# A change to a kernel

A Trainium2 kernel in raw Bass. Each change is traced through the code before it is run; then its result is given, and at the end why.

## The inputs

From the reference program:

~~~python
D_MODEL = 1024
BATCH = 1
SEQ = 512
DEPTH = 2
DEC_BATCH = 1
DEC_SEQ = 64
PAST_LEN = 128
CHUNK = 64
LEFT_CHUNKS = 8
BAND_PAST = LEFT_CHUNKS * CHUNK
BAND = BAND_PAST + CHUNK
N_HEADS = 16
HEAD_DIM = D_MODEL // N_HEADS
REL_CLIP = 128
N_REL = 2 * REL_CLIP + 1
CONV_WIDTH = 31
CONV_STATE = CONV_WIDTH - 1
N_GROUPS = 4
EXPERTS_PER_GROUP = 8
N_EXPERTS = N_GROUPS * EXPERTS_PER_GROUP
TOP_K_IN_GROUP = 2
D_EXPERT = D_MODEL // 4
N_MIXERS = 2
N_ATTN_LAYERS = (DEPTH + 1) // 2
N_CONV_LAYERS = DEPTH // 2
RMS_EPS = 1e-6
LN_EPS = 1e-5
KV_KEEP = min(BAND_PAST, PAST_LEN)
kernel_name = 'streaming_chunkattn_conformerconv_hmoe'
_drawn_inputs = setup_inputs
def setup_inputs(seed: int = 0) -> dict:
    key = jax.random.key(seed)
    ks = jax.random.split(key, 26)
    f32 = jnp.float32
    D = D_MODEL
    A, C, L = N_ATTN_LAYERS, N_CONV_LAYERS, DEPTH
    def nrm(k, shape, scale):
        return jax.random.normal(k, shape, f32) * scale
    return {
        'x_prompt': nrm(ks[0], (BATCH, SEQ, D), 1.0),
        'x_sample': nrm(ks[1], (DEC_BATCH, DEC_SEQ, D), 1.0),
        'cache_attn_k': nrm(ks[2], (A, DEC_BATCH, KV_KEEP, N_HEADS, HEAD_DIM), 1.0),
        'cache_attn_v': nrm(ks[3], (A, DEC_BATCH, KV_KEEP, N_HEADS, HEAD_DIM), 1.0),
        'cache_conv': nrm(ks[4], (C, DEC_BATCH, CONV_STATE, D), 0.5),
        'norm_mix': 1.0 + nrm(ks[5], (L, D), 0.05),
        'norm_ffn': 1.0 + nrm(ks[6], (L, D), 0.05),
        'norm_final': 1.0 + nrm(ks[7], (D,), 0.05),
        'w_qkv': nrm(ks[8], (A, D, 3 * D), D ** -0.5),
        'w_o': nrm(ks[9], (A, D, D), D ** -0.5),
        'rel_table': nrm(ks[10], (A, N_HEADS, N_REL), 0.5),
        'w_pw1': nrm(ks[11], (C, D, 2 * D), D ** -0.5),
        'b_pw1': nrm(ks[12], (C, 2 * D), 0.02),
        'w_dw': nrm(ks[13], (C, CONV_WIDTH, D), CONV_WIDTH ** -0.5),
        'b_dw': nrm(ks[14], (C, D), 0.02),
        'ln_g': 1.0 + nrm(ks[15], (C, D), 0.05),
        'ln_b': nrm(ks[16], (C, D), 0.02),
        'w_pw2': nrm(ks[17], (C, D, D), D ** -0.5),
        'b_pw2': nrm(ks[18], (C, D), 0.02),
        'w_group': nrm(ks[19], (L, D, N_GROUPS), D ** -0.5),
        'b_group': nrm(ks[20], (L, N_GROUPS), 0.01),
        'w_router': nrm(ks[21], (L, D, N_EXPERTS), D ** -0.5),
        'b_router': nrm(ks[22], (L, N_EXPERTS), 0.01),
        'w_gate': nrm(ks[23], (L, N_EXPERTS, D, D_EXPERT), D ** -0.5),
        'w_up': nrm(ks[24], (L, N_EXPERTS, D, D_EXPERT), D ** -0.5),
        'w_down': nrm(ks[25], (L, N_EXPERTS, D_EXPERT, D), D_EXPERT ** -0.5),
    }
def setup_inputs(seed=0):
    import zlib
    import numpy as np
    out = dict(_drawn_inputs(seed))
    spreads = {}
    factors = {'ln_b': 2.939}
    for name, (base, spread) in spreads.items():
        noise = np.random.default_rng([zlib.crc32(name.encode()), seed]).standard_normal(out[name].shape)
        drawn = base * np.exp(spread * noise) if base else spread * noise
        out[name] = __import__('jax').numpy.asarray(drawn.astype(out[name].dtype))
    for name, factor in factors.items():
        out[name] = (out[name] * factor).astype(out[name].dtype)
    return out
~~~

## The kernel

This version passes the check below. Parts that the changes do not touch are left out, as marked.

~~~python
from contextlib import ExitStack
import concourse.bass as bass
from concourse import mybir
F32 = mybir.dt.float32
I32 = mybir.dt.int32
ALU = mybir.AluOpType
ACT = mybir.ActivationFunctionType
AX = mybir.AxisListType
P = 128
ROWS64 = 64
BIG = 3.0e38
class Steps:
    def __init__(self, engine, sem):
        self.engine, self.sem, self.base, self.count = engine, sem, 0, 0
# ... lines 15 to 28 left out
def encoder(nc, x_prompt, x_sample, cache_attn_k, cache_attn_v, cache_conv,
# ... lines 30 to 34 left out
    DEC = x_sample.shape[1]
    TOKENS = SEQ + DEC
    TILES = SEQ // P + 1
    rows = [P] * (TILES - 1) + [DEC]
    C = D // P
# ... lines 40 to 45 left out
    GROUPS = w_group.shape[2]
    EXPERTS = w_router.shape[2]
    PER_GROUP = EXPERTS // GROUPS
# ... lines 49 to 57 left out
    RC = GROUPS + EXPERTS
# ... lines 59 to 67 left out
    with ExitStack() as ctx:
# ... lines 69 to 72 left out
        psum = ctx.enter_context(nc.psum_tensor("bank", [P, 8, 512], F32))
        bank = [psum[:, i, :] for i in range(8)]
# ... lines 75 to 90 left out
        router_w = sb("router_w", [P, C, RC])
        router_b = sb("router_b", [P, RC])
        logits = sb("logits", [P, TILES, RC])
# ... lines 94 to 98 left out
        pen = sb("pen", [P, GROUPS])
        held = sb("held", [P, 2, EXPERTS])
        hot = sb("hot", [P, 2, TILES, EXPERTS])
        picked = sb("picked", [P, TILES, EXPERTS])
        before = sb("before", [P, TILES, EXPERTS])
        tok = sb("tok", [P, 11, TILES])
        gexp = sb("gexp", [P, TILES, GROUPS])
        down_iota = sb("down_iota", [P, EXPERTS])
# ... lines 107 to 166 left out
        part = cut(ring[:, 0, :], [W3, W3] + [TOKENS + DEC, KCOLS, (TILES + 1) * P] * 2 + [2 * SEQ])
# ... lines 168 to 172 left out
        part = cut(ring[:, 1, :], [C * D, HEADS * WIN])
# ... lines 174 to 177 left out
        part = cut(work[:], [PROBS * 2 * SEQ, 2 * 2 * P, 2 * P, EXT + 1])
# ... lines 179 to 186 left out
        part = cut(work[:], [D, D, D, D, FE, FE, FE, D])
# ... lines 188 to 193 left out
        part = cut(work[:], [2 * C * P, 2 * C * P, SPAN, SPAN, TOKENS])
# ... lines 195 to 205 left out
        part = cut(rest, [C * NV, C * STATE, NV, NV, C * 2 * STATE] + [OUTS] * 4)
# ... lines 207 to 227 left out
        dve_steps = sem("dve_steps"); act_steps = sem("act_steps"); pool_steps = sem("pool_steps")
# ... lines 229 to 235 left out
        proj_mm = sem("proj_mm"); proj_ev = sem("proj_ev")
        route_mm = sem("route_mm"); gates_max = sem("gates_max"); gates_exp = sem("gates_exp"); picks = sem("picks"); ranks = sem("ranks"); summed = sem("summed")
        routed = sem("routed"); ranked = sem("ranked"); placed = sem("placed"); far_routed = sem("far_routed")
        far_first = sem("far_first"); far_scattered = sem("far_scattered"); further_known = sem("further_known"); b2_in = sem("b2_in")
        tabbed = sem("tabbed"); tabled = sem("tabled"); x_out = sem("x_out"); gathered = [sem(f"gathered{j}") for j in range(TILES)]
# ... lines 241 to 264 left out
        def norm_act(act, steps, n, j):
            r = rows[j]
# ... lines 267 to 271 left out
        def norm_dve(dve, steps, n, j):
            r = rows[j]
            dve.wait_ge(rooted, TILES * n + j + 1)
            steps.done(nc.vector.reciprocal(ss[0:r, 2, j:j + 1], ss[0:r, 1, j:j + 1]))
            if j == 0:
                dve.wait_ge(gain_in, 16 * (n + 1))
            wait_x(dve, n, j)
            out = (xf if n % 2 else xn)[0:r, j, :]
            nc.vector.scalar_tensor_tensor(out, x[0:r, j, :], ss[0:r, 2, j:j + 1], gain[0:r, 0, :], ALU.mult,
                                           ALU.mult).then_inc(normed, 1)
        TURN_BANKS = ((0, 1), (2, 7))
        def turn_pe(pe, n, j):
            r, at = rows[j], TILES * n + j
            pe.wait_ge(normed, at + 1)
            if at >= 2:
                pe.wait_ge(turn_ev_a, at - 1)
                pe.wait_ge(turn_ev_d, at - 1)
            src = xf_pc if n % 2 else xn_pc
            for c in range(C):
                b = bank[TURN_BANKS[at % 2][c // 4]]
                mm = nc.tensor.transpose(b[:, (c % 4) * P:(c % 4) * P + r], src[0:r, j, c, :],
                                         ident[0:r, 0:r])
            mm.then_inc(turned, 1)
        def turn_copy(eng, copy, n, j, half, done):
            r, at = rows[j], TILES * n + j
            if n == 1 and j == 0:
                for s in range(2):
                    eng.wait_ge(kv_out[s], 64 * PAIRS // 2 + 16)
            eng.wait_ge(turned, at + 1)
            src = bank[TURN_BANKS[at % 2][half]][:].rearrange("p (c t) -> p c t", c=4)
            dst = xw if n % 2 else xt
            copy(dst[:, 4 * half:4 * half + 4, j * P:j * P + r], src[:, :, 0:r]).then_inc(done, 1)
        def turn_act(act, n, j):
            turn_copy(act, nc.scalar.copy, n, j, 0, turn_ev_a)
        def turn_dve(dve, n, j):
            turn_copy(dve, nc.vector.tensor_copy, n, j, 1, turn_ev_d)
        def norms_pe(pe, n):
            for j in range(TILES):
                turn_pe(pe, n, j)
        def norms_act(act, steps, n):
            for j in range(TILES + 1):
                if j >= 1 and n % 2:
                    turn_act(act, n, j - 1)
                if j < TILES:
                    norm_act(act, steps, n, j)
                if j >= 1 and n % 2 == 0 and n < 2 * LAYERS:
                    turn_act(act, n, j - 1)
        def norms_dve(dve, steps, n):
            for j in range(TILES + 2):
                if n > 0 and j < TILES:
                    combine_dve(dve, steps, n // 2 - 1, j)
                if 1 <= j <= TILES:
                    norm_dve(dve, steps, n, j - 1)
                if j >= 2 and n < 2 * LAYERS:
                    turn_dve(dve, n, j - 2)
        def wait_x(eng, n, j):
            if n == 0:
                eng.wait_ge(x_in[j], 16)
            elif n % 2:
                eng.wait_ge(proj_ev, 2 * TILES * (n // 2) + 2 * (j + 1))
            else:
                eng.wait_ge(combined, TILES * (n // 2 - 1) + j + 1)
        def broadcast(row):
            return bass.AP(row.tensor, row.offset, [[0, P], [1, row.shape[-1]]])
        def xt_tile(c, j):
            return xt[:, c, j * P:j * P + rows[j]]
        def project_pe(pe, l, act_t, w, ready):
            LAST = TILES - 1
            def half(j, h, between):
                at = 2 * TILES * l + 2 * j + h
                if 2 * j + h >= 2:
                    pe.wait_ge(proj_ev, at - 1)
                for c in range(C):
                    if c == C // 2:
                        between()
                    if ready is not None and j == h == 0:
                        pe.wait_ge(ready, c + 1)
                    mm = nc.tensor.matmul(bank[3 + h][0:rows[j], :], act_t[:, c, j * P:j * P + rows[j]],
                                          w[:, c, h * HALF:(h + 1) * HALF], start=c == 0, stop=c == C - 1)
                mm.then_inc(proj_mm, 1)
# ... lines 352 to 357 stand in the diff
                        if c == C - 1:
                            mm.then_inc(proj_mm, 1)
            for j in range(LAST):
# ... lines 361 to 379 stand in the diff
        def project_dve(dve, steps, l, bias_row):
            LAST = TILES - 1
            def add(j, h):
                dve.wait_ge(proj_mm, 2 * TILES * l + 2 * j + h + 1)
                r, cols = rows[j], slice(h * HALF, (h + 1) * HALF)
# ... lines 385 to 419 stand in the diff
        def step(t):
            i = t - 1
            if i < 0:
                return None, DEC, KEEP + DEC, SEQ, SEQ
            return i, P, (i + 1) * P, i * P, 0
        SC_LEAD = 1
        PT_LEAD = 3
        HT = TOKENS // 2
        def attn_pe(pe):
            def project(n, s, k, piece):
                def chunk(b, w, h):
                    for c in range(C):
                        mm = nc.tensor.matmul(bank[b][:, 0:HT], wa[s][:, w, c, :], xt[:, c, h * HT:(h + 1) * HT],
                                              start=c == 0, stop=c == C - 1)
                    return mm
                if piece == "q0":
                    pe.wait_ge(wa_in[s], 64 * (k + 1))
                    pe.wait_ge(v_ev, n)
                    chunk(0, 0, 0).then_inc(q_mm, 1)
                if piece == "q1":
                    pe.wait_ge(v4_ev, n)
                    chunk(1, 0, 1).then_inc(q_mm, 1)
                if piece == "k0":
                    pe.wait_ge(q_ev, 2 * n + 1)
                    chunk(0, 1, 0).then_inc(k_mm, 1)
                if piece == "k1":
                    pe.wait_ge(q_ev, 2 * n + 2)
                    chunk(1, 1, 1).then_inc(k_mm, 1)
                if piece == "kc":
                    pe.wait_ge(os_ev, n)
                    pe.wait_ge(krow_ev, n)
                    nc.tensor.transpose(bank[2][:, P:2 * P], kcache[:, s, :], ident[:, :]).then_inc(small_mm, 1)
                if piece in ("v0", "v1"):
                    part = int(piece[1])
                    if part == 0:
                        pe.wait_ge(k_ev, 2 * n + 1)
                    for j in (2 * part, 2 * part + 1):
                        for c in range(C):
                            mm = nc.tensor.matmul(bank[0][:, j * P:(j + 1) * P], xt_tile(c, j), wa[s][:, 2, c, :],
                                                  start=c == 0, stop=c == C - 1)
                    if part == 1:
                        mm.then_inc(v_mm, 1)
                if piece == "v4":
                    pe.wait_ge(k_ev, 2 * n + 2)
                    for c in range(C // 2):
                        for e in range(2):
                            mm = nc.tensor.matmul(bank[1][e * DEC:(e + 1) * DEC, 0:P], xt_tile(2 * c + e, TILES - 1),
                                                  wa[s][:, 2, 2 * c + e, :], start=c == 0, stop=c == C // 2 - 1)
                            if c == C // 2 - 1:
                                mm.then_inc(v4_mm, 1)
            def scores(n, s, t):
                i, q, nk, q0, k0 = step(t)
                g = n * STEPS + t
                if t == 0:
                    pe.wait_ge(q_ev, 2 * n + 2)
                    pe.wait_ge(k_ev, 2 * n + 2)
                    pe.wait_ge(small_ev, n + 1)
                pe.wait_ge(score_free, g + SC_LEAD)
                for h in range(2):
                    hd = slice(h * HD, (h + 1) * HD)
                    mm = nc.tensor.matmul(bank[3 + h][:, 0:nk], qt[s][hd, q0:q0 + P], kt[s][hd, k0:k0 + nk],
                                          start=True, stop=True)
                mm.then_inc(score_mm, 1)
            def turn(n, t):
                i, q, nk, q0, k0 = step(t)
                g = n * STEPS + t
                pe.wait_ge(probs, g + 1)
                pe.wait_ge(pt_ev, g + PT_LEAD)
                for h in range(2):
                    for j in range((nk + P - 1) // P):
                        m = min(P, nk - j * P)
                        if i is None and h == j == 0:
                            nc.tensor.matmul(bank[5][:, 0:q], prob[0:q, t % PROBS, h, 0:P], ident[0:q, 0:q],
                                             start=True, stop=True)
                            continue
                        mm = nc.tensor.transpose(bank[5 + h][0:m, j * q:(j + 1) * q],
                                                 prob[0:q, t % PROBS, h, j * P:j * P + m], ident[0:q, 0:q])
                mm.then_inc(pt_mm, 1)
            def values(n, s, k, t):
                i, q, nk, q0, k0 = step(t)
# ... lines 500 to 575 left out
            for j in range(TILES):
                turn_pe(pe, 0, j)
# ... lines 578 to 649 left out
        def attn_dve(dve, steps):
# ... lines 651 to 664 left out
            def add_bias(n, t):
# ... lines 666 to 676 left out
                else:
                    near = min(nk, WIN)
                    far = nk - near
                    if far:
                        V.tensor_tensor(prob[0:q, b, :, 0:far], psum[0:q, 3:5, 0:far],
                                        here(0, 1).to_broadcast([q, 2, far]), ALU.add)
# ... lines 683 to 685 left out
                V.tensor_reduce(soft[0:q, b, 0, :], prob[0:q, b, :, 0:nk], AX.X, ALU.max, negate=True).then_inc(maxed, 1)
            def normalise(n, t):
# ... lines 688 to 691 left out
                for h in range(2):
                    ins = V.tensor_scalar(prob[0:q, b, h, 0:nk], prob[0:q, b, h, 0:nk], soft[0:q, b, 2, h:h + 1], None,
                                          ALU.mult)
# ... lines 695 to 707 left out
                    if t == 1:
                        sample_copy(n)
                    if t + 2 < STEPS:
                        add_bias(n, t + 2)
                    if more and t in (1, 2):
                        key_copy(n + 1, s2, t - 1)
                if more:
                    value_copy(n + 1, s2, k2)
                    value4_copy(n + 1, s2, k2)
                prompt_copy(n)
            dve.sem_inc(score_free, SC_LEAD)
            for begins_free in (op_ev, *(x for m in (base, *extras) for x in (m.xt_ev_d, m.y_ev_d, m.hid))):
                dve.sem_inc(begins_free, FREE)
            value_copy(0, 0, 0, 3)
            value4_copy(0, 0, 0, 4)
            for h in range(2):
                key_copy(0, 0, h)
            dve.wait_ge(bias_masked, 1)
            PER = 2 * STEPS + 2
            with dve.Fori(0, PAIRS // 2 - 1) as it:
                steps.enter(it, PER)
                for s in range(2):
                    pair(2 * it + s, s, it, True)
            steps.leave(PAIRS // 2 - 1, PER)
            for s in range(2):
                pair(PAIRS - 2 + s, s, PAIRS // 2 - 1, s == 0)
        def cols(n):
            return dyn(n * P, P)
        def heads2d(a):
            return a.rearrange("t h d -> t (h d)")
        def attn_sync(sp):
            wq = w_qkv[0].rearrange("(p c) n -> p c n", c=C)
            def load(n, s):
                for w in range(3):
                    sp.dma_start(wa[s][:, w, :, :], wq[:, :, dyn(w * D + n * P, P)]).then_inc(wa_in[s], 16)
                sp.dma_start(kcache[:, s, :], heads2d(cache_attn_k[0, 0])[:, cols(n)]).then_inc(wa_in[s], 16)
            def load_v(n, s):
                sp.dma_start(vv[s][:, TILES, :], heads2d(cache_attn_v[0, 0])[:, cols(n)]).then_inc(vc_in[s], 16)
            sp.dma_start(wa[0][:, 2, :, :], wq[:, :, 2 * D:2 * D + P]).then_inc(wv_in, 16)
            for w in range(2):
                sp.dma_start(wa[0][:, w, :, :], wq[:, :, w * D:w * D + P]).then_inc(wa_in[0], 16)
            sp.wait_ge(rel_ext, 1)
            sp.dma_start(bias_rows.rearrange("(i c) h m -> (c h) i m", c=COPIES),
                         rel_sb[:, 0:EXT].unsqueeze(1).to_broadcast([P, P // COPIES, EXT])).then_inc(bias_in, 16)
            sp.dma_start(kcache[:, 0, :], heads2d(cache_attn_k[0, 0])[:, 0:P]).then_inc(wa_in[0], 16)
            load_v(0, 0)
            sp.wait_ge(bias_in, 16)
            sp.dma_start(bias, bass.AP(bias_rows.tensor, P - 1, [[HEADS * EXT - 1, P], [EXT, HEADS], [1, WIN]])).then_inc(bias_in, 16)
            load(1, 1)
            load_v(1, 1)
            sp.dma_start(wo_sb, w_o[0].rearrange("(c p) n -> p c n", p=P)).then_inc(wo_in, 16)
            with sp.Fori(0, PAIRS // 2 - 1) as it:
                for s in range(2):
                    n = 2 * it + s
                    sp.wait_ge(v4_mm, 2 * (n + 1))
                    sp.wait_ge(small_mm, n + 1)
                    load(n + 2, s)
                    sp.wait_ge(os_mm, n + 1)
                    load_v(n + 2, s)
        def attn_pool(pool):
            def store(n, s):
                pool.wait_ge(krow_ev, n + 1)
                pool.wait_ge(v_ev, n + 1)
                pool.wait_ge(v4_ev, n + 1)
                for src, dst in ((k_rows[:, s, 0, :], kp_out[0, 0]), (vv[s][:, TILES - 2, :], vp_out[0, 0])):
                    pool.dma_start(heads2d(dst)[:, cols(n)], src).then_inc(kv_out[s], 16)
                for src, dst in ((k_rows[0:DEC, s, 1, :], ks_out[0, 0]), (vv[s][0:DEC, TILES - 1, :], vs_out[0, 0])):
                    pool.dma_start(heads2d(dst)[KEEP - DEC:KEEP, cols(n)], src).then_inc(kv_out[s], 16)
            pool.wait_ge(bias_in, 32)
            pool.memset(bias[0:CHUNK, :, WIN - CHUNK:WIN], -BIG).then_inc(bias_masked, 1)
            zeros = lambda a: gain[:, 1, :].unsqueeze(1).to_broadcast([P, a, D])
            pool.dma_start(x_over.rearrange("(a p) d -> p a d", p=P), zeros(OPAIRS)).then_inc(zeros_in, 16)
            y_rows = y_sorted.rearrange("(a p) d -> p a d", p=P)
            few = SLOTS // P // PAIRS
            rest_rows = slice(PAIRS * few, SLOTS // P)
            for s in range(2):
                pool.dma_start(y_rows[:, rest_rows, s * HALF:(s + 1) * HALF],
                               zeros(SLOTS // P - PAIRS * few)[:, :, 0:HALF]).then_inc(base.y_out[s], 16)
            with pool.Fori(0, PAIRS // 2) as it:
                for s in range(2):
                    store(2 * it + s, s)
                    pool.dma_start(y_rows[:, dyn((2 * it + s) * few, few), :], zeros(few)).then_inc(zeros_in, 16)
        def logits_at(j):
            return bank[4 if j == TILES - 1 else 5][0:rows[j], 0:RC]
        def logits_pe(pe, l, j):
            pe.wait_ge(turn_ev_a, TILES * (2 * l + 1) + j + 1)
            pe.wait_ge(turn_ev_d, TILES * (2 * l + 1) + j + 1)
            if j == 0:
                pe.wait_ge(small_in, 64 * (l + 1))
            if j == TILES - 1:
                pe.wait_ge(proj_ev, 2 * TILES * l + 2 * j)
            elif TILES * l + j >= 1:
                pe.wait_ge(picks, TILES * l + j)
                if j >= 2:
                    pe.wait_ge(tabled, TILES * l + j - 1)
            for c in range(C):
                mm = nc.tensor.matmul(logits_at(j), xw[:, c, j * P:j * P + rows[j]], router_w[:, c, :],
                                      start=c == 0, stop=c == C - 1)
            mm.then_inc(route_mm, 1)
        def ranks_pe(pe, l, j):
            out = bank[6][:, j * EXPERTS:(j + 1) * EXPERTS]
            last = j == TILES - 1
            pe.wait_ge(picks, TILES * l + j + 1)
            if j >= 1:
                pe.wait_ge(summed, (TILES - 1) * l + j)
                pe.wait_ge(placed, TILES * l + j)
                nc.tensor.matmul(out, ones[:], before[:, j, :], start=True, stop=False)
            nc.tensor.matmul(out, lower[:], picked[:, j, :], start=j == 0, stop=True).then_inc(ranked, 1)
            if last:
                nc.tensor.matmul(bank[7][:, 0:EXPERTS], ones[:], before[:, j, :], start=True, stop=False)
                nc.tensor.matmul(bank[7][:, 0:EXPERTS], ones[:], picked[:, j, :], start=False, stop=True).then_inc(ranks, 1)
        def table_pe(pe, l, j):
            r, out = rows[j], bank[5][:, RC:RC + EPAIRS]
            pe.wait_ge(routed, TILES * l + j + 1)
            for k in range(2):
                for e in range(2):
                    mm = nc.tensor.matmul(out[e * CAP:(e + 1) * CAP, :], rank_hot[0:r, k, :], expert_tok[0:r, k, e::2],
                                          start=k == 0, stop=k == 1)
                    if k == 1:
                        mm.then_inc(tabbed, 1)
        def router_act(act, l):
            act.wait_ge(gates_max, 2 * l + 1)
            nc.scalar.activation(gexp[:], gexp[:], ACT.Exp).then_inc(gates_exp, 1)
            act.wait_ge(gates_max, 2 * l + 2)
            nc.scalar.activation(tok[:, 6, :], tok[:, 6, :], ACT.Exp).then_inc(gates_exp, 1)
        def choose_dve(dve, steps, l, j, part):
            V, do, r = nc.vector, steps.done, rows[j]
            t = lambda i: tok[0:r, i, j:j + 1]
            lg, le = logits[0:r, j, 0:GROUPS], logits[0:r, j, GROUPS:RC]
            kept, second_of, some = held[0:r, 0, :], held[0:r, 1, :], cand[0:r, :]
            few = down_iota[0:r, EXPERTS - GROUPS:EXPERTS]
            if part == 0:
                dve.wait_ge(route_mm, TILES * l + j + 1)
                do(V.tensor_tensor(logits[0:r, j, :], logits_at(j), router_b[0:r, :], ALU.add))
                do(V.tensor_reduce(t(0), lg, AX.X, ALU.max))
                do(V.scalar_tensor_tensor(some[:, 0:GROUPS], lg, t(0), few, ALU.is_equal, ALU.mult))
                do(V.tensor_reduce(t(1), some[:, 0:GROUPS], AX.X, ALU.max))
# ... lines 845 to 856 stand in the diff
            do(V.tensor_reduce(t(5), some, AX.X, ALU.max))
            if j >= 2:
                dve.wait_ge(summed, (TILES - 1) * l + j)
            V.scalar_tensor_tensor(picked[0:r, j, :], down_iota[0:r, :], t(5), hot[0:r, 0, j, :], ALU.is_equal,
                                   ALU.add).then_inc(picks, 1)
            do(V.tensor_scalar(hot[0:r, 1, j, :], down_iota[0:r, :], t(5), None, ALU.is_equal))
            if j == 0:
                V.tensor_copy(before[:, 1, :], picked[:, 0, :]).then_inc(summed, 1)
            elif j < TILES - 1:
                V.tensor_tensor(before[:, j + 1, :], before[:, j, :], picked[:, j, :], ALU.add).then_inc(summed, 1)
        def slots_dve(dve, steps, l, j):
            V, do, r = nc.vector, steps.done, rows[j]
            do(V.tensor_scalar(expert_tok[0:r], hot[0:r, :, j, :], token_no[0:r, j:j + 1], None, ALU.mult))
            dve.wait_ge(ranked, TILES * l + j + 1)
            do(V.tensor_copy(rank_sb[:, j, :], bank[6][:, j * EXPERTS:(j + 1) * EXPERTS]))
            dve.sem_inc(placed, 1)
            do(V.tensor_tensor(at_slot[0:r, :, j, :], hot[0:r, :, j, :],
                               rank_sb[0:r, j, :].unsqueeze(1).to_broadcast([r, 2, EXPERTS]), ALU.mult))
            do(V.tensor_reduce(slot_f[0:r, :, j], at_slot[0:r, :, j, :], AX.X, ALU.add))
            V.tensor_tensor(rank_hot[0:r], r_iota[0:r, :].unsqueeze(1).to_broadcast([r, 2, CAP]),
                            slot_f[0:r, :, j].unsqueeze(2).to_broadcast([r, 2, CAP]), ALU.is_equal).then_inc(routed, 1)
        def table_dve(dve, steps, l, j):
            V, do, here = nc.vector, steps.done, bank[5][:, RC:RC + EPAIRS]
            dve.wait_ge(tabbed, 2 * (TILES * l + j + 1))
            if j == 0:
                do(V.tensor_copy(held_tok[:], here))
            else:
                do(V.tensor_tensor(held_tok[:], held_tok[:], here, ALU.add))
            if j == TILES - 1:
                do(V.tensor_scalar(no_tok[:], held_tok[:], 0.0, float(2 * SLOTS), ALU.is_equal, ALU.mult))
                do(V.scalar_tensor_tensor(tok_at[:], held_tok[:], -1.0, no_tok[:], ALU.add, ALU.add))
                do(V.tensor_tensor(slot_at[:], slot_no[:], no_tok[:], ALU.add))
            dve.sem_inc(tabled, 1)
        def router_dve(dve, steps, l):
            V, do = nc.vector, steps.done
            def over_tiles(a):
                return a.unsqueeze(1).to_broadcast([P, TILES, EXPERTS])
            rank = rank_sb[:]
            dve.wait_ge(ranks, l + 1)
            dve.wait_ge(routed, TILES * (l + 1))
            do(V.tensor_tensor(qcmp, bank[7][:, 0:EXPERTS].unsqueeze(2).to_broadcast([P, EXPERTS, MAXQ]),
                               qrow[:].unsqueeze(1).to_broadcast([P, EXPERTS, MAXQ]), ALU.is_gt))
            do(V.tensor_reduce(more_tiles[:], qcmp, AX.X, ALU.add))
            do(V.tensor_tensor_scan(ends[:, 1:1 + EXPERTS], more_tiles[:], zero_e[:], 0.0, ALU.add, ALU.add))
            do(V.scalar_tensor_tensor(shift[:], ends[:, 0:EXPERTS], float(CAP), more_row[:], ALU.mult, ALU.add))
            do(V.tensor_tensor(place[:, 0, :, :], rank, over_tiles(first_row[:]), ALU.add))
            do(V.scalar_tensor_tensor(place[:, 1, :, :], rank, float(CAP), over_tiles(shift[:]), ALU.is_ge, ALU.mult))
            do(V.tensor_tensor(place[:, 0, :, :], place[:, 0, :, :], place[:, 1, :, :], ALU.add))
            do(V.tensor_tensor(at_slot[:], hot[:], place[:, 0, :, :].unsqueeze(1).to_broadcast([P, 2, TILES, EXPERTS]),
                               ALU.mult))
            do(V.tensor_reduce(slot_f[:], at_slot[:], AX.X, ALU.add))
            do(V.tensor_copy(slot[:], slot_f[:]))
            do(V.scalar_tensor_tensor(far_f[:], slot_f[:], float(EXPERTS * CAP), far_row[:, 0:2 * TILES].rearrange(
                "p (k j) -> p k j", k=2), ALU.is_lt, ALU.mult))
            do(V.tensor_tensor(far_f[:], far_f[:], slot_f[:], ALU.add))
            V.tensor_scalar(far_slot[:], far_f[:], float(-EXPERTS * CAP), None, ALU.add).then_inc(far_routed, 1)
            do(V.tensor_tensor(ocmp[:], orow[:].unsqueeze(2).to_broadcast([P, OVER, EXPERTS]),
                               ends[:, 1:1 + EXPERTS].unsqueeze(1).to_broadcast([P, OVER, EXPERTS]), ALU.is_ge))
            do(V.tensor_reduce(oexp[:], ocmp[:], AX.X, ALU.add))
            do(V.tensor_scalar(over_expert[:], oexp[:], float(EXPERTS - 1), None, ALU.min))
            do(V.tensor_scalar(ofew[:], orow[:, 0:OVER:2], ends[:, EXPERTS:EXPERTS + 1], None, ALU.is_lt))
            do(V.tensor_reduce(opairs[:], ofew[:], AX.X, ALU.add))
            do(V.tensor_copy(over_count[:], opairs[:]))
            do(V.tensor_copy(over_total[:], ends[:, EXPERTS:EXPERTS + 1]))
            dve.sem_inc(further_known, 1)
            far = far_row[:, 0:2 * TILES].rearrange("p (k j) -> p k j", k=2)
            for part, op in ((early_slot, ALU.is_ge), (late_slot, ALU.is_lt)):
                do(V.scalar_tensor_tensor(far_f[:], slot_f[:], float(EARLY_PAIRS * P), far, op, ALU.mult))
                do(V.tensor_tensor(part[:], far_f[:], slot_f[:], ALU.add))
            dve.sem_inc(further_known, 1)
            V.tensor_tensor(gexp[:], logits[:, :, 0:GROUPS], tok[:, 0, :].unsqueeze(2).to_broadcast([P, TILES, GROUPS]),
                            ALU.subtract).then_inc(gates_max, 1)
            V.tensor_tensor(tok[:, 6, :], tok[:, 4, :], tok[:, 2, :], ALU.subtract).then_inc(gates_max, 1)
            dve.wait_ge(gates_exp, 2 * l + 1)
            do(V.tensor_reduce(tok[:, 7, :], gexp[:], AX.X, ALU.add))
            dve.wait_ge(gates_exp, 2 * l + 2)
            do(V.tensor_scalar(tok[:, 8, :], tok[:, 6, :], 1.0, None, ALU.add))
            do(V.tensor_tensor(tok[:, 8, :], tok[:, 8, :], tok[:, 7, :], ALU.mult))
            do(V.reciprocal(gate_w[:, 0, :], tok[:, 8, :]))
            do(V.tensor_tensor(gate_w[:, 1, :], gate_w[:, 0, :], tok[:, 6, :], ALU.mult))
        def experts_pool(pool, l):
# ... lines 938 to 944 left out
            def far_rows(j, k):
                pool.indirect_dma_start(x_over, bass.IndirectOffsetOnAxis(far_slot[0:rows[j], k, j:j + 1], 0),
                                        xf[0:rows[j], j, :], None, bounds_check=OVER * CAP - 1, oob_is_err=False).then_inc(
# ... lines 948 to 982 left out
        def y_rows_in(pool, j, k, part):
            pool.indirect_dma_start(y_at[k][j][0:rows[j], :], None, y_sorted,
                                    bass.IndirectOffsetOnAxis(part[0:rows[j], k, j:j + 1], 0),
# ... lines 986 to 994 left out
        def combine_dve(dve, steps, l, j):
            r = rows[j]
            dve.wait_ge(gathered[j], landed(j, l + 1))
            steps.done(nc.vector.scalar_tensor_tensor(x[0:r, j, :], y_at[0][j][0:r, :], gate_w[0:r, 0, j:j + 1],
                                                      x[0:r, j, :], ALU.mult, ALU.add))
            nc.vector.scalar_tensor_tensor(x[0:r, j, :], y_at[1][j][0:r, :], gate_w[0:r, 1, j:j + 1],
                                           x[0:r, j, :], ALU.mult, ALU.add).then_inc(combined, 1)
# ... lines 1002 to 1041 left out
        def ex_hid_dve(dve, m, i, s):
            dve.wait_ge(m.silu, i + 1)
            nc.vector.tensor_tensor(hid, sg, bank[2 + s][:, FE:2 * FE], ALU.mult).then_inc(m.hid, 1)
# ... lines 1045 to 1123 left out
        def first_loads(sp, l, s):
# ... lines 1125 to 1130 left out
            if s == 1:
                def x_store(j):
                    sp.wait_ge(normed, TILES * (2 * l + 1) + j + 1)
                    sp.dma_start(x_rows[j * P:j * P + rows[j], :], xf[0:rows[j], j, :]).then_inc(x_out, 16)
# ... lines 1135 to 1144 left out
        def experts_sync(sp, l):
            if l == 1:
                sp.wait_ge(proj_ev, 2 * TILES * (l + 1))
# ... lines 1148 to 1283 left out
        def conv_act(act, steps):
# ... lines 1285 to 1304 left out
            def products(n, s, some):
                for m in some:
# ... lines 1307 to 1372 left out
        def conv_dve(dve, steps):
# ... lines 1374 to 1379 left out
            def gated(n, s, h):
# ... lines 1381 to 1385 left out
                if h == 0:
                    V.scalar_tensor_tensor(u[s][:, STATE:STATE + GT], bank[0][:, 0:GT], a, sig[:, 0:GT],
                                           ALU.add, ALU.mult).then_inc(glu_done, 1)
                    return
                V.scalar_tensor_tensor(u[s][:, STATE + GT:STATE + SEQ], bank[2][:, 0:SEQ - GT], a, sig[:, GT:SEQ], ALU.add,
                                       ALU.mult)
                V.scalar_tensor_tensor(u[s][:, SPAN - DEC:SPAN], bank[2][:, SEQ - GT:GT], a, sig[:, SEQ:TOKENS],
                                       ALU.add, ALU.mult).then_inc(glu_done, 1)
                dve.wait_ge(glu_done, 2 * n + 2 + GLU_LEAD)
            def taps(n, s, more):
# ... lines 1396 to 1399 left out
                steps.done(V.tensor_scalar(acc[0], src(first), w(first), cvec[s][:, TAPS:TAPS + 1], ALU.mult, ALU.add))
                steps.behind(V.tensor_scalar(acc[1], src(first + 1), w(first + 1), None, ALU.mult))
                for t in range(first + 2, TAPS - 1):
                    a = acc[(t - first) % 2]
                    steps.behind(V.scalar_tensor_tensor(a, src(t), w(t), a, ALU.mult, ALU.add))
# ... lines 1405 to 1410 left out
                for out, cut_, m in outs:
                    ins = V.scalar_tensor_tensor(out, u[s][:, t + cut_.start:t + cut_.stop], w(t), a[:, cut_], ALU.mult, ALU.add)
# ... lines 1413 to 1429 left out
            for k in range(LAST_PE):
                t = LAST_SIDE + k
                ins = V.tensor_scalar(diag[k], ident[:], chan[:, C - 1, t:t + 1], None, ALU.mult)
# ... lines 1433 to 1449 left out
            for c in range(C):
                V.tensor_tensor(dw[:, c, :], dw[:, c, :], sig[:], ALU.mult).then_inc(scaled, 1)
# ... lines 1452 to 1456 left out
        def _(sp):
            sp.dma_start(rel_sb[:, P - 1:P - 1 + WIN],
                         rel_rev[0, :, 0:WIN].unsqueeze(0).to_broadcast([COPIES, HEADS, WIN])).then_inc(rel_in, 16)
            for j in range(TILES):
                src = x_prompt[0, j * P:(j + 1) * P, :] if j < TILES - 1 else x_sample[0]
                sp.dma_start(x[0:rows[j], j, :], src).then_inc(x_in[j], 16)
# ... lines 1463 to 1465 left out
            for l in range(LAYERS):
# ... lines 1467 to 1470 left out
                for src, dst in ((w_group[l], router_w[:, :, 0:GROUPS]), (w_router[l], router_w[:, :, GROUPS:RC])):
                    sp.dma_start(dst, src.rearrange("(p c) n -> p c n", c=C)).then_inc(small_in, 16)
                for src, dst in ((b_group[l], router_b[:, 0:GROUPS]), (b_router[l], router_b[:, GROUPS:RC])):
# ... lines 1474 to 1487 left out
            for j in range(TILES):
                sp.wait_ge(normed, TILES * 2 * LAYERS + j + 1)
                dst = y_prompt[0, j * P:(j + 1) * P, :] if j < TILES - 1 else y_sample[0]
                sp.dma_start(dst, xn[0:rows[j], j, :]).then_inc(out_done, 16)
            sp.wait_ge(out_done, 16 * (TILES + 2))
        @block.gpsimd
        def _(pool):
# ... lines 1495 to 1498 left out
            for t, fill, cmp, pat, mult, b in ((ident, 1.0, ALU.not_equal, [[-1, P]], 1, 0),):
                steps.done(pool.memset(t[:], 0.0))
                pool.affine_select(out=t[:], in_=t[:], compare_op=cmp, fill=fill, base=b, pattern=pat,
                                   channel_multiplier=mult).then_inc(consts, 1)
            pool.wait_ge(rel_in, 16)
            pool.tensor_copy(rel_sb[:, 0:P - 1], rel_sb[:, P - 1:P].to_broadcast([P, P - 1])).then_inc(rel_ext, 1)
# ... lines 1505 to 1518 left out
            steps.done(pool.tensor_copy(down_iota[:], down_i[:]))
            steps.done(pool.tensor_copy(orow[:], up_i[:, 0:OVER]))
            steps.done(pool.tensor_scalar(first_row[:], up_i[:, 0:EXPERTS], float(CAP), None, ALU.mult))
            steps.done(pool.tensor_scalar(more_row[:], down_iota[:], -1.0, float(CAP), ALU.add, ALU.mult))
            steps.done(pool.tensor_scalar(qrow[:], orow[:, 1:1 + MAXQ], float(CAP), None, ALU.mult))
            for t in (zero_e, hot, picked, tok):
# ... lines 1525 to 1604 left out
~~~

## The check

Each version is built for the chip and then run in the instruction-level simulator with its race detector on. The run must end, and the outputs must be finite and agree with the reference within bounds. A version can fail by a data race, a semaphore race, a deadlock, NaN or inf, wrong values, a read of memory that it has not written, or a refusal by the build. The simulator fills memory that was never written with NaN and refuses most reads of bytes that still belong to an earlier tile.

## Change 1, to the kernel above

~~~diff
--- before.py
+++ after.py
@@ -352,6 +352,12 @@
             def both_halves():
                 pe.wait_ge(proj_ev, 2 * TILES * l + 2 * LAST - 1)
                 for c in range(C):
+                    if c == C // 2:
+                        ranks_pe(pe, l, LAST - 2)
+                    if c == C // 2 + 1:
+                        table_pe(pe, l, LAST - 3)
+                    if c == C // 2 + 2:
+                        turn_pe(pe, 2 * l + 1, LAST - 1)
                     for h in range(2):
                         mm = nc.tensor.matmul(bank[3][h * DEC:(h + 1) * DEC, :], act_t[:, c, SEQ:TOKENS],
                                               w[:, c, h * HALF:(h + 1) * HALF], start=c == 0, stop=c == C - 1)
@@ -361,19 +367,17 @@
                 half(j, 0, lambda: None)
                 if j >= 3:
                     table_pe(pe, l, j - 3)
+                if j >= 2:
+                    ranks_pe(pe, l, j - 2)
                 if j >= 1:
                     turn_pe(pe, 2 * l + 1, j - 1)
                 half(j, 1, lambda: logits_pe(pe, l, j - 1) if j >= 1 else None)
-                if j >= 1:
-                    ranks_pe(pe, l, j - 1)
             both_halves()
-            table_pe(pe, l, LAST - 3)
-            turn_pe(pe, 2 * l + 1, LAST - 1)
             logits_pe(pe, l, LAST - 1)
+            table_pe(pe, l, LAST - 2)
             turn_pe(pe, 2 * l + 1, LAST)
             logits_pe(pe, l, LAST)
             ranks_pe(pe, l, LAST - 1)
-            table_pe(pe, l, LAST - 2)
             table_pe(pe, l, LAST - 1)
             ranks_pe(pe, l, LAST)
             table_pe(pe, l, LAST)
@@ -385,35 +389,37 @@
                 src = bank[3][h * DEC:(h + 1) * DEC, :] if j == LAST else bank[3 + h][0:r, :]
                 nc.vector.tensor_tensor(x[0:r, j, cols], x[0:r, j, cols], src, ALU.add).then_inc(proj_ev, 1)
             for j in range(TILES):
+                if j == LAST:
+                    turn_dve(dve, 2 * l + 1, j - 1)
+                    table_dve(dve, steps, l, j - 3)
+                    slots_dve(dve, steps, l, j - 2)
                 if bias_row is not None:
                     r = rows[j]
                     steps.done(nc.vector.tensor_tensor(x[0:r, j, :], x[0:r, j, :], bias_row[0:r, :], ALU.add))
                 add(j, 0)
                 if j == LAST:
                     add(j, 1)
-                    turn_dve(dve, 2 * l + 1, j - 1)
-                    table_dve(dve, steps, l, j - 3)
-                    slots_dve(dve, steps, l, j - 2)
+                    choose_dve(dve, steps, l, j - 1, 0)
                     norm_dve(dve, steps, 2 * l + 1, j)
-                    choose_dve(dve, steps, l, j - 1, 0)
+                    choose_dve(dve, steps, l, j - 1, 1)
                     turn_dve(dve, 2 * l + 1, j)
-                    choose_dve(dve, steps, l, j - 1, 1)
+                    choose_dve(dve, steps, l, j - 1, 2)
                     continue
                 if j >= 1:
                     turn_dve(dve, 2 * l + 1, j - 1)
                     if j >= 3:
                         table_dve(dve, steps, l, j - 3)
-                    for part in range(2):
+                    for part in range(3):
                         choose_dve(dve, steps, l, j - 1, part)
                 add(j, 1)
                 norm_dve(dve, steps, 2 * l + 1, j)
                 if j >= 2:
                     slots_dve(dve, steps, l, j - 2)
-            for part in range(2):
-                choose_dve(dve, steps, l, LAST, part)
-                if part == 0:
-                    table_dve(dve, steps, l, LAST - 2)
-                    slots_dve(dve, steps, l, LAST - 1)
+            choose_dve(dve, steps, l, LAST, 0)
+            table_dve(dve, steps, l, LAST - 2)
+            slots_dve(dve, steps, l, LAST - 1)
+            choose_dve(dve, steps, l, LAST, 1)
+            choose_dve(dve, steps, l, LAST, 2)
             table_dve(dve, steps, l, LAST - 1)
             slots_dve(dve, steps, l, LAST)
             table_dve(dve, steps, l, LAST)
@@ -845,12 +851,14 @@
                 do(V.tensor_scalar(pen[0:r, :], few, t(1), -BIG, ALU.not_equal, ALU.mult))
                 return
             grouped = lambda a: a.rearrange("p (g e) -> p g e", g=GROUPS)
-            do(V.tensor_tensor(grouped(kept), grouped(le), pen[0:r, :].unsqueeze(2).to_broadcast([r, GROUPS, PER_GROUP]),
-                               ALU.add))
-            do(V.tensor_reduce(t(2), kept, AX.X, ALU.max))
-            do(V.scalar_tensor_tensor(some, kept, t(2), down_iota[0:r, :], ALU.is_equal, ALU.mult))
-            do(V.tensor_reduce(t(3), some, AX.X, ALU.max))
-            do(V.tensor_scalar(hot[0:r, 0, j, :], down_iota[0:r, :], t(3), None, ALU.is_equal))
+            if part == 1:
+                do(V.tensor_tensor(grouped(kept), grouped(le), pen[0:r, :].unsqueeze(2).to_broadcast([r, GROUPS, PER_GROUP]),
+                                   ALU.add))
+                do(V.tensor_reduce(t(2), kept, AX.X, ALU.max))
+                do(V.scalar_tensor_tensor(some, kept, t(2), down_iota[0:r, :], ALU.is_equal, ALU.mult))
+                do(V.tensor_reduce(t(3), some, AX.X, ALU.max))
+                do(V.tensor_scalar(hot[0:r, 0, j, :], down_iota[0:r, :], t(3), None, ALU.is_equal))
+                return
             do(V.scalar_tensor_tensor(second_of, hot[0:r, 0, j, :], -BIG, kept, ALU.mult, ALU.add))
             do(V.tensor_reduce(t(4), second_of, AX.X, ALU.max))
             do(V.scalar_tensor_tensor(some, second_of, t(4), down_iota[0:r, :], ALU.is_equal, ALU.mult))
~~~

### Trace

1. The diff, hunk by hunk.
   - `both_halves`: inside the bank 3 accumulation, `ranks_pe(LAST-2)` (bank 6) comes at c=4, `table_pe(LAST-3)` (bank 5) at c=5 and `turn_pe(LAST-1)` (turn banks) at c=6.
   - PE loop: `ranks_pe` moves from after `half(j, 1)` with j-1 to after `half(j, 0)` with j-2. In the tail, `table_pe(LAST-2)` moves from behind `ranks_pe(LAST-1)` to directly behind `logits_pe(LAST-1)`.
   - `project_dve`: at j=LAST the turn, table and slots calls go ahead of the adds; `choose_dve` is called in three parts.
   - `choose_dve`: part 1 now ends after the `hot[0:r, 0, j, :]` write, and part 2 takes the rest.

2. With SEQ=512, TILES=5 and LAST=4. PE order for l=0:
   - half(0,0), half(0,1)
   - half(1,0), turn 0, half(1,1) with logits 0
   - half(2,0), ranks 0, turn 1, half(2,1) with logits 1
   - half(3,0), table 0, ranks 1, turn 2, half(3,1) with logits 2
   - both_halves with ranks 2, table 1, turn 3
   - logits 3, table 2, turn 4, logits 4, ranks 3, table 3, ranks 4, table 4.

3. DVE order:
   - adds of 0, norm 0
   - add(1,0), turn 0, choose 0, add(1,1), norm 1
   - add(2,0), turn 1, choose 1, add(2,1), norm 2, slots 0
   - add(3,0), turn 2, table 0, choose 2, add(3,1), norm 3, slots 1
   - turn 3, table 1, slots 2, add(4,0), add(4,1), choose(3,0), norm 4, choose(3,1), turn 4, choose(3,2)
   - choose(4,0), table 2, slots 3, choose(4,1), choose(4,2), table 3, slots 4, table 4.

4. Can the two orders deadlock early on? ranks 0 waits for `picks` 1, from choose 0, whose logits 0 sit in half(1,1). DVE runs choose 0 before add(1,1), and logits 0 needs only turn 0 from DVE, so it proceeds. slots 0 waits for `ranked` 1, given by ranks 0 after half(2,0), which needs `proj_ev` 3 from add(1,0). table 0 waits for `routed` 1 from slots 0. ranks 1 needs `picks` 2, `summed` 1 and `placed` 1, all issued by DVE by the end of its j=2 trip. logits 2 needs `tabled` 1 from table_dve 0, whose `tabbed` 2 was given earlier on PE. These chains go forward.

5. Can the last trip deadlock? `both_halves` first waits for `proj_ev` 7, which is add(3,0). At c=4, ranks 2 needs `picks` 3, `summed` 2 and `placed` 2; slots 1 gives the last and needs `ranked` 2 from ranks 1. At c=5, table 1 needs `routed` 2, also from slots 1. At c=6, turn 3 needs `normed` 9 (at=8) and both turn semaphores at 7, meaning tile 1 evicted. DVE's turn 3, table 1 and slots 2 wait for exactly these three, and the adds follow. Had the adds stayed first, slots 2 would still have come; either way no cycle forms here.

6. The tail: logits 3 needs turn 3 copied, `picks` 3 and `tabled` 2 (table_dve 1). choose(3,0) needs `route_mm` 4. turn 4 needs norm 4, which follows choose(3,0). logits 4 uses bank 4 and waits for `proj_ev` 8, add(3,1). ranks 3 waits for `picks` 4 and `placed` 3. choose(4,0) waits for `route_mm` 5. table_dve 2 finds `tabbed` 6 given. Every wait is met.

7. Does interleaving other groups disturb bank 3's accumulation? The two groups in bank 3 occupy partitions 0–63 and 64–127. The Trainium skill's PSUM page states that a first matmul clears the written bits only over its own bank and quadrants. Banks 5, 6 and the turn banks are others, so both sums stand.

8. Do the split parts of `choose_dve` lose scratch? Between choose(3,0) and (3,1) only norm 4 runs, writing `ss` and `xf`; between (3,1) and (3,2) only turn 4, writing `xw`. `pen`, `held` and `cand` are untouched by the printed norm and turn lines. This closes.

9. Are `rank_hot` and `expert_tok` overwritten under table_pe? slots 2 rewrites them after table_dve 1, which waited for `tabbed` 4; slots 3 follows table_dve 2 likewise. Closed. Bank 6: ranks 2 writes after `placed` 2, so slots 1's copy out of that bank has finished.

10. Bank 5 is shared: `logits_at(j)` is `bank[5][0:rows[j], 0:RC]` for j<4, and table_pe's `out` is `bank[5][:, RC:RC + EPAIRS]`, written in halves `e * CAP:(e + 1) * CAP`. Which reads must precede each table write?
    - table 0 waits for `routed` 1; slots 0 follows choose 1, so the bank 5 read of logits 1 is over; logits 2 has not been issued.
    - table 1 waits for `routed` 2; slots 1 follows choose 2 and table_dve 0. Both reads are over.
    - table 2 now follows logits 3 at once. Its only wait is `pe.wait_ge(routed, TILES * l + j + 1)`, value 3, given by slots 2.

11. Is choose(3,0) ordered against table 2? Its read is `V.tensor_tensor(logits[0:r, j, :], logits_at(j), router_b[0:r, :], ALU.add)`, released by `route_mm` 4. On DVE, slots 2 comes before add(4,0), add(4,1) and choose(3,0), so `routed` 3 precedes that read and says nothing of its end. On PE no wait lies between logits 3 and table 2 except `routed`. The PE write and the DVE read of bank 5 are therefore unordered.

12. Was something ordering this earlier? The old tail put table 2 behind ranks 3, and ranks_pe holds `pe.wait_ge(picks, TILES * l + j + 1)`, value 4, given at the end of choose 3 after the bank 5 read. Moving table 2 ahead drops that cover.

13. Do disjoint columns excuse it? The PSUM page says a TensorE write and a VectorE read in one bank and quadrant collide even at disjoint columns. Logits 3 covers all 128 partitions, and the table writes lie in the same quadrants. The kernel guards this very case in the other direction: logits_pe waits for `tabled` before writing columns beside the table's. The later turn, logits 4 and table 3 bring nothing similar: table 3 follows ranks 3 and its `picks` 4, and logits 4 is in bank 4.

14. Forecast: waits resolve, values and scratch hold, but table 2's write to bank 5 is unordered with choose(3,0)'s read, in both layers. Actual overlap in time depends on the schedule, since two adds lie between slots 2 and the read; the missing order exists on every schedule. A PSUM bank conflict reported by the race detector is the likely first failure.

Verdict before the run: it fails with a data race (chance of passing: 17 in 100).

### Result

The version failed with a data race.

~~~text
PsumBankConflict: PSUM bank conflict (core 0): DVE READ(bank) and the earlier PE WRITE(bank) both use PSUM bank 5, partitions 0-31, and nothing orders them: the earlier instruction is PE instruction #1264 and engine DVE is only synchronized with PE instructions through #1261.
Prior Instruction I-5705 :  PE Matmult out=[dt.float32@bank_set+2596:[[4096, 64], [1, 16]]] in=[dt.float32@qcmp_flat_set+160:[[256, 128], [2, 16]], dt.float32@qcmp_flat_set+64:[[256, 128], [1, 64]]] start_tensor_calc=False stop_tensor_calc=True tile_size=(128, 64) tile_position=(0, 0)  update:S[tabbed]++1
Current Instruction I-3275 : DVE TensorTensor wait:S[route_mm]>=4 out=[dt.float32@logits_set+108:[[180, 128], [1, 36]]] in=[dt.float32@bank_set+2560:[[4096, 128], [1, 36]], dt.float32@router_b_set:[[36, 128], [1, 36]]] op=AluOpType.add  update:S[dve_steps]++1
~~~

## Trying a fix

Step 11 found it: PE #1264, the `tabbed` matmul into bank 5 partitions 0-31, is table 2; the DVE read waiting `route_mm` 4 is choose(3,0), synchronized only through #1261. Table 2 needs a wait after that read; turn 4's `normed` 10 supplies it.

~~~diff
--- before.py
+++ after.py
@@ -375,6 +375,6 @@
             both_halves()
             logits_pe(pe, l, LAST - 1)
+            turn_pe(pe, 2 * l + 1, LAST)
             table_pe(pe, l, LAST - 2)
-            turn_pe(pe, 2 * l + 1, LAST)
             logits_pe(pe, l, LAST)
             ranks_pe(pe, l, LAST - 1)
~~~

Turn 4 waits for `normed` 10 (20 in layer 1), which norm 4 gives after choose(3,0) has read bank 5, so table 2 now follows that read. No count changes. Logits 4 still follows without needing table 2 evicted, and table_dve 2 comes after choose(4,0), so no cycle forms. Table 3 keeps its `picks` 4. The remaining risk is a fault elsewhere in the reordering that this one hid, which seems small. Chance of passing: 87 in 100.

The patched version passed the check.

The pass confirms that the order through `normed` 10 closes the reported conflict and that the patched order ends with right values; the patched version was not run on a chip. The fault is cured, since the table write now follows the read. Given up is table 2 directly behind logits 3: it also waits for norm 4, more than the read requires, but stays ahead of `ranks_pe(LAST-1)`. The matmul that the message names writes partitions 0 to 63, as its `[4096, 64]` shows; partitions 0-31 are the quadrant that the message reports.

## Why change 1 failed

A semaphore wait covers another engine's access only if the counted increment comes after that access; one given earlier says nothing of its end. The Trainium skill's PSUM page has engines kept apart by bank and quadrant, so separate columns are no excuse. Before the change, the `picks` wait in `ranks_pe` protected these lines, and so did the `turn_ev_d` wait of logits 4: it too stood ahead of table 2, and DVE's turn 4 gave its increment after choose(3,0). A run on the chip can go wrong, with a `PSUM_COLLISION`.

The trace in hindsight. The forecast was right. Steps 10 to 13 decided it: the shared bank, the early `routed`, the lost cover of `picks` and the disjoint columns that excuse nothing.

Step 12 is loose in one point: `picks` 4 is "given at the end of choose 3", but the increment sits on the `picked` write, and the `hot[0:r, 1, j, :]` write follows it. It still comes after the bank 5 read, so the argument holds.

Step 9's claim about `placed` rests on `Steps`, whose `done` is left out. The "in both layers" of step 14 follows from the code, but the message shows only one pair. The pass of the patched version settles that the waits of steps 4 to 6 do not deadlock with table 2 behind turn 4.

To carry over. When a matmul group is moved earlier on the PE queue, list the waits of the calls it passes, and check that each VectorE or ScalarE access to its PSUM bank and quadrant, at other columns too, is still ordered before or after its write.
